# A change to a kernel

A Trainium2 kernel in Tile. Each change is traced through the code before it is run; then its result is given, and at the end why.

## The inputs

From the reference program:

~~~python
D_MODEL = 1024
BATCH = 1
SEQ = 512
DEPTH = 2
CHUNK = 64
NORM_EPS = 1e-6
FFN_HALF = 0.5
D_FF = 2816
A_HEAD_DIM = 64
A_WIDTH = D_MODEL // 2
A_HEADS = A_WIDTH // A_HEAD_DIM
W_LORA = 64
A_LORA = 64
G_LORA = 128
GN_EPS = 64e-5
A_PROJ = 3 * A_WIDTH + W_LORA + A_LORA + G_LORA
A_SPLITS = (A_WIDTH, 2 * A_WIDTH, 3 * A_WIDTH, 3 * A_WIDTH + W_LORA,
            3 * A_WIDTH + W_LORA + A_LORA)
B_WIDTH = D_MODEL // 2
B_BLOCKS = 8
B_BLOCK_DIM = B_WIDTH // B_BLOCKS
CONV_WIDTH = 4
LRU_C = 8.0
IN_PROJ = A_PROJ + 2 * B_WIDTH
C_HEAD_DIM = 64
C_HEADS = D_MODEL // C_HEAD_DIM
C_WIDTH = C_HEADS * C_HEAD_DIM
Q_BLOCK = 128
HEAD_DIM = 64
A_GROUPS = 4
A_WIDTH_2 = A_GROUPS * HEAD_DIM
A_CHUNK = 128
B_HEADS = 4
B_WIDTH_2 = B_HEADS * HEAD_DIM
RET_CHUNK = 128
ROPE_BASE = 10000.0
C_HEADS_2 = 8
C_KV_HEADS = 2
C_WIDTH_2 = C_HEADS_2 * HEAD_DIM
C_KV_WIDTH = C_KV_HEADS * HEAD_DIM
CMP_BLOCK = 32
CMP_STRIDE = 16
SEL_BLOCK = 64
N_SEL = 8
WINDOW = 512
CONV_WIDTH_2 = 3
def setup_inputs(seed=0):
    out = dict(first_inputs(seed))
    for name, value in second_inputs(seed + 1).items():
        if name != "x":
            out[name + "_2"] = value
    return out
def setup_inputs(seed=0):
    import zlib
    import numpy as np
    out = dict(_drawn_inputs(seed))
    spreads = {}
    factors = {'l0_k_k': 3.532, 'l0_gate_a_b': 8.0, 'l0_gate_x_b': 8.0}
    for name, (base, spread) in spreads.items():
        noise = np.random.default_rng([zlib.crc32(name.encode()), seed]).standard_normal(out[name].shape)
        drawn = base * np.exp(spread * noise) if base else spread * noise
        out[name] = __import__('jax').numpy.asarray(drawn.astype(out[name].dtype))
    for name, factor in factors.items():
        out[name] = (out[name] * factor).astype(out[name].dtype)
    return out
~~~

## The kernel

This version passes the check below. Parts that the changes do not touch are left out, as marked.

~~~python
from contextlib import ExitStack
import numpy as np
import concourse.bass as bass
import concourse.tile as tile
from concourse import mybir
from concourse._compat import with_exitstack
F32 = mybir.dt.float32
F32R = mybir.dt.float32r
AF = mybir.ActivationFunctionType
ALU = mybir.AluOpType
ADD, SUB, MUL, MAX, MIN = ALU.add, ALU.subtract, ALU.mult, ALU.max, ALU.min
P = 128
T = 512
D = 1024
DFF = 2816
# ... lines 16 to 22 stand in the diff
def shape_tables():
    tabs = {}
    i = np.arange(P)
    tabs["ident"] = np.eye(P)
# ... lines 27 to 42 left out
    return off, np.concatenate(parts, axis=1).astype(np.float32)
# ... lines 44 to 46 left out
    same = i[:, None] // 64 == i[None, :] // 64
# ... lines 48 to 59 left out
def hybrid_tables():
    f = np.float32
    i = np.arange(P)
    half = 32
# ... lines 64 to 76 left out
    neg = np.where(i[None, :] <= i[:, None], 0.0, -1e30)
    ok = [(np.arange(32)[None, :] * 16 + 31 <= (i + P * j)[:, None]) & (np.arange(32)[None, :] < 31)
          for j in range(NTT)]
    tab = np.concatenate([cos, sin] + dec + [zeta] + xi + [perm, neg]
# ... lines 81 to 87 left out
class Net:
    def __init__(self, ctx, tc, t):
        self.tc, self.nc, self.t = tc, tc.nc, t
        self.pool = ctx.enter_context(tc.tile_pool(name="sb", bufs=1))
        self.psum = ctx.enter_context(tc.tile_pool(name="ps", bufs=8, space=bass.MemoryType.PSUM))
# ... lines 93 to 95 left out
    def name(self, p):
        self.n += 1
        return f"{p}{self.n}"
    def A(self, dt=F32):
        return self.pool.tile([P, T], dt, name=self.name("a"), tag="A", bufs=A_BUFS)
    def W(self, kind, dt):
# ... lines 102 to 108 stand in the diff
        o, n = CONST_OFF[name]
        return self.consts[:, o:o + n]
    def act(self, out, in_, func, bias=0.0, scale=1.0):
        self.nc.scalar.activation(out, in_, func, bias=bias, scale=scale)
    def tt(self, out, a, b, op):
        self.nc.vector.tensor_tensor(out, a, b, op=op)
    def stt(self, out, a, s, b, op0, op1):
        self.nc.vector.scalar_tensor_tensor(out, a, s, b, op0=op0, op1=op1)
    def ts(self, out, a, s1, op0, s2=None, op1=None):
        if op1 is None:
            self.nc.vector.tensor_scalar(out, a, s1, None, op0=op0)
        else:
            self.nc.vector.tensor_scalar(out, a, s1, s2, op0=op0, op1=op1)
    def mm(self, out, lhsT, rhs, start=True, stop=True, skip=False):
        self.nc.tensor.matmul(out, lhsT, rhs, start=start, stop=stop, skip_group_check=skip)
    def split(self, src):
        hi, lo = self.A(F32R), self.A(F32R)
        self.nc.scalar.copy(hi, src)
        self.tt(lo, src, hi.bitcast(F32), SUB)
        return hi, lo
# ... lines 129 to 134 stand in the diff
            r = ap.shape[0]
            lo = 0
            while lo < r:
                take = min(r - lo, P - n)
# ... lines 139 to 148 left out
        work, base = [], 0
# ... lines 150 to 156 left out
    def fill_cols(self, dst, parts, n, base):
        st = self.pool.tile([P, P], F32, name=self.name("cst"), tag="cst", bufs=4)
        for name, ap, lo, take, at in parts:
            self.nc.sync.dma_start(st[at:at + take, :], ap[lo:lo + take, :])
        ps = self.PS()
        self.nc.tensor.transpose(ps[:, :n], st[:n, :], self.const("ident")[:n, :n])
        self.nc.vector.tensor_copy(dst[:, base:base + n], ps[:, :n])
        for name, ap, lo, take, at in parts:
# ... lines 165 to 167 left out
    def col(self, name, i=0, n=1):
        dst, o = self.cols[name]
        return dst[:, o + i:o + i + n]
    def wsplit(self, w, k0, nk, segs, rows=None, pairs=False):
        ncols = sum(n for _, n in segs)
        m = nk * ncols
        raw = self.W("r", F32)
        rv = raw[:, :m].rearrange("p (k c) -> p k c", k=nk)
        o = 0
        for c0, n in segs:
            if rows is None:
                self.nc.sync.dma_start(
                    rv[:, :, o:o + n],
                    w[k0 * P:(k0 + nk) * P, c0:c0 + n].rearrange("(k p) c -> p k c", p=P))
            else:
                for ps, src in rows(w, k0, nk, c0, n):
                    self.nc.sync.dma_start(rv[ps, :, o:o + n], src)
            o += n
        hi, lo = self.W("h", F32R), self.W("l", F32R)
        if pairs:
            parts = []
            for g in range(2):
                src = raw[:, :m].rearrange("p (k g r d) -> p g k r d", g=2, r=4, d=64)[:, g]
                dst = [z[:, :m].rearrange("p (k r g d) -> p g k r d", g=2, r=4, d=64)[:, g] for z in (hi, lo)]
                parts.append((src, dst[0], dst[1]))
        else:
            parts = [(raw[:, :m], hi[:, :m], lo[:, :m])]
        for src, h_, l_ in parts:
            self.nc.scalar.copy(h_, src)
            self.tt(l_, src, h_.bitcast(F32), SUB)
        self.background()
        return (hi[:, :m].rearrange("p (k c) -> p k c", k=nk),
                lo[:, :m].rearrange("p (k c) -> p k c", k=nk))
# ... lines 201 to 203 left out
    def chunks(self, w, segs, kt, kc=4, rows=None, pairs=False):
        for k0 in range(0, kt, kc):
            nk = min(kc, kt - k0)
            parts = [self.wsplit(w, k0, nk, [seg], rows, pairs) for seg in segs]
            yield [(k0 + k, [(hi[:, k, n * P:(n + 1) * P], lo[:, k, n * P:(n + 1) * P])
                             for seg, (hi, lo) in zip(segs, parts) for n in range(seg[1] // P)])
                   for k in range(nk)]
    def all_chunks(self, *args, **kw):
        return [x for part in self.chunks(*args, **kw) for x in part]
    def three(self, out, w, x, sl, first, last):
        self.mm(out, w[0], x[0][:, sl], first, False)
        self.mm(out, w[0], x[1][:, sl], False, False)
        self.mm(out, w[1], x[0][:, sl], False, last)
    def gemm(self, w, segs, rhs, kc=4, **kw):
        kt = len(rhs)
        psl = [self.PS() for _, n in segs for _ in range(n // P)]
        for part in self.chunks(w, segs, kt, kc, **kw):
            for n, ps in enumerate(psl):
                for k, tiles in part:
                    self.three(ps, tiles[n], rhs[k], FULL, k == 0, k == kt - 1)
        return psl
    def by_halves(self, w, segs, rhs, **kw):
        kt = len(rhs)
        ws = list(self.all_chunks(w, segs, kt, **kw))
        for sl in HALVES:
            psl = [self.PS() for _ in ws[0][1]]
            for k, tiles in ws:
                for ps, wt in zip(psl, tiles):
                    self.three(ps[:, :256], wt, rhs[k], sl, k == 0, k == kt - 1)
            yield sl, psl
    def opening(self, start, rhs):
# ... lines 235 to 242 stand in the diff
            for k, tiles in ws:
                for ps, wt in zip(psl, tiles):
                    self.three(ps[:, sl], wt, rhs[k], sl, k == 0, k == KD - 1)
            yield psl
    def gemm_tok(self, w, segs, rhs):
        kt = len(rhs)
        ncols = sum(n for _, n in segs)
        psl = [self.PS() for _ in range(NTT)]
        kc = 1024 // ncols
        for k0 in range(0, kt, kc):
            nk = min(kc, kt - k0)
            hi, lo = self.wsplit(w, k0, nk, segs)
            for j in range(NTT):
                js = slice(j * P, (j + 1) * P)
                for k in range(nk):
                    xh, xl = rhs[k0 + k]
                    first, last = (k0 + k == 0), (k0 + k == kt - 1)
                    self.mm(psl[j][:, :ncols], xh[:, js], hi[:, k, :], first, False)
# ... lines 261 to 266 stand in the diff
            for j in range(acc.shape[1] // P):
                self.mm(ps[:, n:n + 1], acc[:, j * P:(j + 1) * P], self.const("inv_d"))
# ... lines 269 to 275 left out
        ps = self.token_sums([acc], ps)
# ... lines 277 to 285 left out
        ps = ps[:, :n * P]
# ... lines 287 to 298 left out
        rows = []
# ... lines 300 to 324 left out
    def stats(self):
# ... lines 326 to 328 left out
        ps = self.PS()
        r = self.rstd(acc, 1e-6, ps)
        R = self.A()
# ... lines 332 to 354 left out
        ys, acc = [], None
# ... lines 356 to 362 left out
        nxt = []
        last = self.by_halves(w, [(full * P, nl * P)], rhs, kc=8 // nl)
        first = self.opening(start, nxt)
# ... lines 366 to 384 left out
    def tail(self, last, first, statistics, operands):
# ... lines 386 to 389 left out
        R = statistics(sl, psl)
# ... lines 391 to 396 left out
        steps = [(0, 2), (2, 1), (3, 1)] + [(b, 2) for b in range(4, KF, 2)]
        hid, last = [], None
# ... lines 399 to 408 left out
        held = {}
# ... lines 410 to 421 left out
        hid = self.hidden(self.t[p + "_w_in"], rhs, psl, evacuate, stats)
# ... lines 423 to 425 left out
        ps = self.PS()
# ... lines 427 to 459 left out
    def mixer0(self, rhs, psl, feed, start):
        nc, t = self.nc, self.t
        L = "l0_"
        tab = [self.A() for _ in range(4)]
# ... lines 464 to 489 left out
        _, R = self.stats()
        lo, glo, k0, k1 = shifted(6, 2, psl=psl)
# ... lines 492 to 517 left out
        rs = self.head_rsqrt(sqs, "blkind", 1e-24, MAX)
# ... lines 519 to 524 left out
        bc = lambda m: m.unsqueeze(1).to_broadcast([P, 4, P])
        v4 = lambda z: z.rearrange("p (q t) -> p q t", t=P)
        v3 = lambda z: z.rearrange("p (c t) -> p c t", t=64)
        q4 = [slice(i * P, (i + 1) * P) for i in range(4)]
        H = [self.pool.tile([P, 1024], F32, name=self.name("h"), tag="H", bufs=2) for _ in range(2)]
# ... lines 530 to 533 left out
                nc.tensor.transpose(ps[:, q4[j]], src[:, q4[j]], self.const("ident"))
# ... lines 535 to 574 left out
        def unit(p, h, at, rt_, bt, kt, at_t):
# ... lines 576 to 590 left out
                nc.tensor.transpose(ps[:, q4[q]], W[:, q4[q]], self.const("ident"))
            X, Z = self.A(), self.A()
# ... lines 593 to 597 left out
            for l in range(1, 6):
# ... lines 599 to 615 left out
                X, Z = Xn, Zn
# ... lines 617 to 688 left out
        rs = self.head_rsqrt(sqs, "blkind_64", 64e-5, ADD)
        mix = []
# ... lines 691 to 706 left out
        for nm in ("gate_a_w", "gate_x_w"):
# ... lines 708 to 720 left out
        us, as_ = [], []
# ... lines 722 to 765 left out
        for ps in self.gemm(w, [(i * 2 * P, 2 * P)], rhs):
# ... lines 767 to 770 left out
    def softplus_neg(self, lam, scale):
        S = lambda: self.S(4)
        ab, e, den, z, z2, acc, mx = S(), S(), S(), S(), S(), S(), S()
        self.act(ab, lam, AF.Abs)
        self.act(e, ab, AF.Exp, scale=-1.0)
# ... lines 776 to 790 left out
    def mixer1(self, rhs, psl, feed, start):
# ... lines 792 to 794 left out
        qk, v = {}, {}
        def query(ps, scale):
            o = self.A()
# ... lines 798 to 827 stand in the diff
            for u in range(2):
                us = slice(u * 256, u * 256 + 256)
                j = 2 * jj + u
                self.act(o[:, us], ps[:, us], AF.Identity, scale=r[:, j:j + 1])
                v[b, j] = o[:, us]
        held = {}
        first = [products(0, jj) for jj in range(2)]
        for part in first:
            next(part)
        r, R = self.stats()
        for part in first:
            next(part, None)
        for p in range(2):
            for i in range(2):
                qk[p, i] = query(psl[2 * i + p], 1.0 if i else 0.125)
# ... lines 843 to 853 stand in the diff
                ["q6", "v3"], ["k6", "w3"], ["q7"], ["k7"], [], []]
        mix = []
        heads = [(p, h) for p in range(KD) for h in range(2)]
        def work(s):
            return [project(int(n), "qk".index(kind)) if kind in "qk" else products(int(n), "vw".index(kind))
                    for kind, n in (more[s] if s < len(more) else [])]
        before, atts, units = None, [], work(0)
# ... lines 861 to 867 stand in the diff
                    next(unit, None)
            if before:
                atts.append(next(before))
            if now:
# ... lines 872 to 875 left out
            if len(atts) == 2:
# ... lines 877 to 881 left out
                hi, lo = self.A(F32R), self.A(F32R)
                nc.scalar.copy(hi, out)
                self.tt(lo, out, hi.bitcast(F32), SUB)
                mix.append((hi, lo))
# ... lines 886 to 892 stand in the diff
        order = (3, 2, 1, 0)
        hs = slice(h * 64, h * 64 + 64)
        ps = [self.PS(), self.PS(), self.PS()]
# ... lines 896 to 902 stand in the diff
        for x in (1, 2, 0):
            n = wid[x]
# ... lines 905 to 931 left out
        held = {}
# ... lines 933 to 957 left out
        gs, bs = self.S(8), self.S(8)
# ... lines 959 to 963 left out
    def post_ln(self, w, rhs, l, gate, ln, nxt, start, rows=None):
# ... lines 965 to 995 left out
        first = self.opening(start, nxt_rhs)
# ... lines 997 to 1019 left out
        def operands(sl, RM):
            for k in range(KD):
# ... lines 1022 to 1033 left out
                self.act(self.x[k][:, sl], d, AF.Identity, scale=self.col(f"{ln}_g{l}", k),
                         bias=self.col(f"{ln}_b{l}", k))
        return nxt_rhs, self.tail(last, first, statistics, operands)
    def conv_ffn(self, l, rhs, psl, nxt, start):
# ... lines 1038 to 1053 left out
        hid = self.hidden(t["w_up"][l], rhs, psl, evacuate)
        return self.post_ln(t["w_down"][l], hid, l, 40, "ln2", nxt, start)
    def hybrid(self, l, rhs, first, nxt, start):
        nc, t = self.nc, self.t
        w = t["w_in2"][l]
        tab = [self.A() for _ in range(5)]
        for i in range(5):
# ... lines 1061 to 1115 stand in the diff
            b3 = lambda z: z.unsqueeze(2).to_broadcast([P, 4, 64])
            m, q, r = self.S(4), self.S(4), self.S(4)
            o, sq = self.A(), self.A()
            o, sq = o[:, :256], sq[:, :256]
            nc.vector.tensor_reduce(m, v3(vg[j]), axis=mybir.AxisListType.X, op=ADD)
            self.ts(m, m, 1.0 / 64, MUL)
            self.tt(v3(o), v3(vg[j]), b3(m), SUB)
            self.act(sq, o, AF.Square)
            nc.vector.tensor_reduce(q, v3(sq), axis=mybir.AxisListType.X, op=ADD)
# ... lines 1125 to 1134 stand in the diff
                for h in range(2):
                    g = 2 * p + h
                    self.mm(ps[h * 64:h * 64 + 64, j * P:(j + 1) * P], vn[j][:, g * 64:g * 64 + 64],
                            wst[:, g * P:(g + 1) * P])
            y = self.A()
# ... lines 1140 to 1147 stand in the diff
        pr = self.PS()
        self.mm(pr, tab[4][:, :P], a)
        self.tt(o, a, tab[0], MUL)
# ... lines 1151 to 1173 stand in the diff
            for j in range(NTT):
                nc.tensor.transpose(ps[:, q4[j]], k[:, q4[j]], self.const("ident"))
            kt = self.A()
            nc.scalar.copy(kt, ps)
            sc = []
            for h in range(2):
                hs = slice(h * 64, h * 64 + 64)
                ps = self.PS()
                for j in range(NTT):
                    self.mm(ps[:, q4[j]], k[hs, q4[j]], q[hs, q4[j]])
# ... lines 1184 to 1189 stand in the diff
                self.tt(vz[:, :P], vr[j][:, p * P:(p + 1) * P], zeta[:, p * P:(p + 1) * P], MUL)
                for h in range(2):
                    hs = slice(h * 64, h * 64 + 64)
                    self.mm(kv[hs, j * 64:j * 64 + 64], kt[:, j * P + h * 64:j * P + h * 64 + 64],
                            vz[:, h * 64:h * 64 + 64])
            st = self.A()
            nc.vector.tensor_copy(st[:, :64], kv[:, :64])
            for j in range(1, NTT - 1):
                for h in range(2):
# ... lines 1199 to 1204 stand in the diff
                    hs = slice(h * 64, h * 64 + 64)
                    self.mm(ps[hs, q4[j]], vr[j][:, p * P + h * 64:p * P + h * 64 + 64], sc[h][:, q4[j]],
                            j == 0, False)
                    if j:
                        self.mm(ps[hs, q4[j]], st[hs, j * 64 - 64:j * 64], qx[hs, q4[j]], False, j == NTT - 1)
# ... lines 1210 to 1215 stand in the diff
            self.mm(ps, self.const("blk_64"), outs[p])
            d, s_ = self.A(), self.A()
            self.tt(d, outs[p], ps, SUB)
# ... lines 1219 to 1349 stand in the diff
          "c_w1_k", "c_w2_k", "c_pos_v", "c_w1_v", "c_w2_v", "w_out", "ln1_g", "ln1_b", "w_up", "conv_w",
          "conv_b", "w_down", "ln2_g", "ln2_b"]
RENAMED = {"w_in": "w_in2", "w_out": "w_out2"}
def column_entries(t):
    flat = lambda a: a.rearrange("(a b) -> a b", b=P)
    first, e, late = [], [], []
# ... lines 1356 to 1372 left out
def program(ctx, tc, t, out):
    net = Net(ctx, tc, t)
    net.load_consts()
    first, then, late = column_entries(t)
# ... lines 1377 to 1379 left out
    net.bg = net.load_cols(then) + net.load_cols(late)
    starts = {f: net.ffn_start(t[f + "_w_in"]) for f in FFNS}
# ... lines 1382 to 1388 stand in the diff
    opening = net.opening(starts["l0_ffn1"], rhs := [])
    next(opening)
# ... lines 1391 to 1421 left out
~~~

## The check

Each version is built for the chip and then run in the instruction-level simulator with its race detector on. The run must end, and the outputs must be finite and agree with the reference within bounds. A version can fail by a data race, a semaphore race, a deadlock, NaN or inf, wrong values, a read of memory that it has not written, or a refusal by the build. The simulator fills memory that was never written with NaN and refuses most reads of bytes that still belong to an earlier tile. Tile gives a tile its slot at its first write; tiles of one tag take their slots in the order in which the code first writes them, while other ready work may be reordered; a deadlock over slots is found when the kernel is built. The race detector takes semaphore waits and drains, with what follows from them, as order. Queue order serves between TensorE's matmuls and transposes, except in the row-tile case below; on another engine it does not order a compute instruction's write after an earlier compute instruction's read, whatever the distance. It also counts as data races, when nothing orders them, two engines on one PSUM bank and 32-partition quadrant, reads included; two matmuls from different row tiles of one tiling mode into one bank and quadrant; and two Pool instructions in which different Q7 cores both read or both write the same 16 partitions, the cores being counted from each operand's start partition. A wait on an engine's compute instruction covers its earlier compute instructions. Most reads of SBUF or PSUM bytes last written under another tensor's name are refused, padding included.

## Change 1, to the kernel above

~~~diff
--- before.py
+++ after.py
@@ -16,7 +16,7 @@
 KD = D // P
 KF = DFF // P
 NTT = T // P
-A_BUFS = 70
+A_BUFS = 69
 W_BUFS = {"r": 3, "h": 4, "l": 4}
 HALVES = (slice(0, 256), slice(256, 512))
 FULL = slice(0, T)
@@ -102,7 +102,7 @@
         return self.pool.tile([P, 1024], dt, name=self.name("w" + kind), tag="w" + kind,
                               bufs=W_BUFS[kind])
     def S(self, n):
-        return self.pool.tile([P, n], F32, name=self.name("s"), tag=f"s{n}", bufs=4)
+        return self.pool.tile([P, n], F32, name=self.name("s"), tag=f"s{n}", bufs=12 if n <= 8 else 4)
     def PS(self):
         return self.psum.tile([P, T], F32, name=self.name("p"), tag="ps", bufs=8)
     def const(self, name):
@@ -129,6 +129,14 @@
     def load_consts(self):
         self.consts = self.pool.tile([P, CONST.shape[1]], F32, name="consts")
         self.nc.sync.dma_start(self.consts, self.t["consts"])
+        self.masks = self.pool.tile([P, 3 * P], mybir.dt.bfloat16, name="masks")
+        self.nc.gpsimd.memset(self.masks, 0.0)
+        self.nc.vector.tensor_copy(self.masks[:, :P], self.const("ident"))
+        for i, op in ((1, ALU.is_gt), (2, ALU.is_ge)):
+            m = self.masks[:, i * P:(i + 1) * P]
+            step = 1 if i == 1 else -1
+            self.nc.gpsimd.affine_select(m, m, pattern=[[step, P]], compare_op=op, fill=-1e30, base=0,
+                                         channel_multiplier=-step)
     def load_cols(self, entries):
         groups, cur, n = [], [], 0
         for name, ap in entries:
@@ -235,8 +243,8 @@
         if start is None:
             while True:
                 yield []
-        w, segs, kc = start
-        ws = list(self.all_chunks(w, segs, KD, kc))
+        w, segs, kc, *pairs = start
+        ws = list(self.all_chunks(w, segs, KD, kc, pairs=bool(pairs)))
         yield None
         psl = [self.PS() for _ in ws[0][1]]
         for sl in HALVES:
@@ -261,6 +269,28 @@
                     self.mm(psl[j][:, :ncols], xh[:, js], lo[:, k, :], False, False)
                     self.mm(psl[j][:, :ncols], xl[:, js], hi[:, k, :], False, last)
         return psl
+    def tok_weights(self, w, c0):
+        return [self.wsplit(w, k0, 4, [(c0, 256)]) for k0 in (0, 4)]
+    def tok_pair(self, ws, rhs, jj):
+        ps = self.PS()
+        for k in range(KD):
+            hi, lo = ws[k // 4]
+            xh, xl = rhs[k]
+            for u in range(2):
+                js = slice((2 * jj + u) * P, (2 * jj + u + 1) * P)
+                us = slice(u * 256, u * 256 + 256)
+                self.mm(ps[:, us], xh[:, js], hi[:, k % 4, :], k == 0 and u == 0, False, True)
+                self.mm(ps[:, us], xh[:, js], lo[:, k % 4, :], False, False, True)
+                self.mm(ps[:, us], xl[:, js], hi[:, k % 4, :], False, k == KD - 1, True)
+            if k == 3:
+                yield ps
+    def column_tile(self, w, c0, rhs):
+        ps = self.PS()
+        for part in self.chunks(w, [(c0, P)], KD, kc=8):
+            for k, (tile_,) in part:
+                self.three(ps, tile_, rhs[k], FULL, k == 0, k == KD - 1)
+                if k == 3:
+                    yield ps
     def token_sums(self, accs, ps):
         n = 0
         for acc in accs:
@@ -798,30 +828,14 @@
             self.stt(o, ps, scale, R, MUL, MUL)
             return o
         def project(p, i):
-            ps = self.PS()
-            for half in self.chunks(w, [(i * D + p * P, P)], KD, kc=8):
-                for k, (tile_,) in half:
-                    self.three(ps, tile_, rhs[k], FULL, k == 0, k == KD - 1)
-                    if k == 3:
-                        yield
+            for ps in self.column_tile(w, i * D + p * P, rhs):
+                yield
             qk[p, i] = query(ps, 1.0 if i else 0.125)
-        def weights(b):
-            return [self.wsplit(w, k0, 4, [(2 * D + b * 256, 256)]) for k0 in (0, 4)]
         def products(b, jj):
             if jj == 0:
-                held[b] = weights(b)
-            ps = self.PS()
-            for k in range(KD):
-                hi, lo = held[b][k // 4]
-                xh, xl = rhs[k]
-                for u in range(2):
-                    js = slice((2 * jj + u) * P, (2 * jj + u + 1) * P)
-                    us = slice(u * 256, u * 256 + 256)
-                    self.mm(ps[:, us], xh[:, js], hi[:, k % 4, :], k == 0 and u == 0, False, True)
-                    self.mm(ps[:, us], xh[:, js], lo[:, k % 4, :], False, False, True)
-                    self.mm(ps[:, us], xl[:, js], hi[:, k % 4, :], False, k == KD - 1, True)
-                if k == 3:
-                    yield
+                held[b] = self.tok_weights(w, 2 * D + b * 256)
+            for ps in self.tok_pair(held[b], rhs, jj):
+                yield
             values(b, jj, ps)
         def values(b, jj, ps):
             o = self.A()
@@ -843,11 +857,6 @@
         consts = [self.A(F32R) for _ in range(1)]
         tri, low = consts[0][:, :P], consts[0][:, P:2 * P]
         nc.vector.tensor_copy(consts[0][:, :256], self.consts[:, slice(CONST_OFF["tri"][0], CONST_OFF["tri"][0] + 256)])
-        bf = self.pool.tile([P, 256], mybir.dt.bfloat16, name="bf")
-        nc.vector.tensor_copy(bf[:, :P], self.const("ident"))
-        nc.vector.memset(bf[:, P:], 0.0)
-        nc.gpsimd.affine_select(bf[:, P:], bf[:, P:], pattern=[[1, P]], compare_op=ALU.is_gt, fill=-1e30,
-                                base=0, channel_multiplier=-1)
         self.tc.keep_in_program_order(nc.scalar.preload_act_table_set("natural_log_exp_and_others"))
         val = lambda p, j, h: v[p // 2, j][:, (p % 2) * P + h * 64:(p % 2) * P + h * 64 + 64]
         more = [["q2"], ["k2", "q3"], ["k3"], ["v1"], ["w1"], ["q4", "k4"], ["v2"], ["w2"], ["q5"], ["k5"],
@@ -861,7 +870,7 @@
         for s, (p, h) in enumerate(heads + [(None, None)]):
             now = None
             if p is not None:
-                now = self.stick(qk[p, 0], qk[p, 1], h, (tri, low), bf)
+                now = self.stick(qk[p, 0], qk[p, 1], h, (tri, low))
                 next(now)
                 for unit in units:
                     next(unit, None)
@@ -886,7 +895,7 @@
                 atts = []
             before = now
         return self.postnorm(t[L + "w_out"], mix, L + "mix_post_g", feed, start)
-    def stick(self, q, k, h, masks, bf):
+    def stick(self, q, k, h, masks):
         nc = self.nc
         wid = [512, 512, 256]
         view = lambda tl: [tl[0], tl[1][:, :384], tl[2][:, :256], tl[1][:, 384:]]
@@ -896,7 +905,7 @@
         z = view(ps)
         for i in (1, 3, 2, 0):
             self.mm(z[i], k[hs, i * P:(i + 1) * P], q[hs, i * P:], i != 3, False, True)
-            self.mm(z[i][:, :P], bf[:, :P], bf[:, P:], False, True, True)
+            self.mm(z[i][:, :P], self.masks[:, :P], self.masks[:, P:2 * P], False, True, True)
         yield
         sp = [self.A() for _ in range(3)]
         hi, lo = [self.A(F32R) for _ in range(3)], [self.A(F32R) for _ in range(3)]
@@ -1061,55 +1070,87 @@
             nc.sync.dma_start(tab[i], t["hybrid_tab"][:, i * T:(i + 1) * T])
         q4 = [slice(i * P, (i + 1) * P) for i in range(4)]
         v4 = lambda z: z.rearrange("p (q t) -> p q t", t=P)
-        bc4 = lambda m: m.unsqueeze(1).to_broadcast([P, 4, P])
-        us = []
-        for ps in first[:2]:
-            u = self.A()
-            self.act(u, ps, AF.Gelu_apprx_tanh)
-            us.append(u)
-        qk = [self.rotated(ps, 1.0, tab) for ps in first[2:]]
-        lng, lnb = self.A(), self.A()
-        for tile_, nm in ((lng, "a_ln_g"), (lnb, "a_ln_b")):
-            nc.gpsimd.dma_start(tile_[:, :256], t[nm][l:l + 1].rearrange("o g d -> o (g d)").to_broadcast([P, 256]))
+        w1 = []
+        for nm in "kv":
+            w1.append(self.W("r", F32).rearrange("p (j e) -> p j e", e=64))
+            nc.sync.dma_start(w1[-1], t["c_w1_" + nm][l].rearrange("(j p) e -> p j e", p=P))
+        w2 = self.A()
+        nc.gpsimd.dma_start(w2[0:64, 0:64], t["c_w2_k"][l])
+        nc.gpsimd.dma_start(w2[64:128, 0:64], t["c_w2_v"][l])
+        ln = self.A()
+        for i, nm in enumerate(("a_ln_g", "a_ln_b")):
+            nc.gpsimd.dma_start(ln[:, i * 256:i * 256 + 256],
+                                t[nm][l:l + 1].rearrange("o g d -> o (g d)").to_broadcast([P, 256]))
         bs = self.A()
         for g in range(4):
             nc.gpsimd.dma_start(bs[(g % 2) * 64:(g % 2) * 64 + 64, (g // 2) * P:(g // 2 + 1) * P],
                                 t["a_bs"][l, g:g + 1, :].to_broadcast([64, P]))
         ws = self.A()
         nc.gpsimd.dma_start(v4(ws), t["a_ws"][l].rearrange("g t s -> t g s"))
-        ps = self.PS()
-        for g in range(4):
-            nc.tensor.transpose(ps[:, q4[g]], ws[:, q4[g]], self.const("ident"))
-        wst = self.A()
-        nc.scalar.copy(wst, ps)
-        nc.gpsimd.affine_select(v4(wst), v4(wst), pattern=[[0, 4], [1, P]], compare_op=ALU.is_ge, fill=0.0,
-                                base=0, channel_multiplier=-1)
-        vg, vr, vs_, vw, gt = [], [], [], [], []
-        for ps in self.gemm_tok(w, [(256, 256), (1024, 256)], rhs):
+        q = []
+        for ps in first:
+            q.append(self.A())
+            self.ts(q[-1], ps, 0.125, MUL)
+        st = []
+        for i in range(2):
+            for ps in self.column_tile(w, 2048 + i * P, rhs):
+                pass
+            st.append(self.shifted_pairs(ps))
+        kk = []
+        for c0 in (2304, 2560):
+            for ps in self.column_tile(w, c0, rhs):
+                pass
+            kk.append(self.A())
+            nc.scalar.copy(kk[-1], ps)
+        hid = self.compressed(l, st, w1)
+        us, vg = [], []
+        for i in range(2):
+            for ps in self.column_tile(w, i * P, rhs):
+                pass
+            us.append(self.A())
+            self.act(us[-1], ps, AF.Gelu_apprx_tanh)
+        half = self.tok_weights(w, 256)
+        for jj in range(2):
+            for ps in self.tok_pair(half, rhs, jj):
+                pass
             o = self.A()
-            self.act(o[:, :256], ps[:, :256], AF.Gelu_apprx_tanh)
-            nc.scalar.copy(o[:, 256:], ps[:, 256:])
-            vg.append(o[:, :256])
-            vr.append(o[:, 256:])
+            self.act(o, ps, AF.Gelu_apprx_tanh)
+            vg += [o[:, :256], o[:, 256:]]
+        kc, vz = self.compressed_heads(hid, w2)
+        vals, gt = [], []
         for ps in self.gemm_tok(w, [(2432, 128), (2688, 152)], rhs):
             o = self.A()
             nc.scalar.copy(o[:, :256], ps[:, :256])
             self.act(o[:, 256:280], ps[:, 256:280], AF.Tanh, scale=0.5)
             self.ts(o[:, 256:280], o[:, 256:280], 0.5, MUL, 0.5, ADD)
-            vs_.append(o[:, :P])
-            vw.append(o[:, P:2 * P])
+            vals.append((o[:, :P], o[:, P:2 * P]))
             gt.append(o[:, 256:280])
-        mix = self.gating(l, us, vg, lng, lnb, wst, bs)
-        mix += self.retention(l, w, rhs, qk, vr, tab)
-        mix += self.nsa(l, w, rhs, vs_, vw, gt, tab)
+        mix = []
+        def others():
+            yield from self.retention(l, w, rhs, tab, mix)
+            yield from self.gating(us, vg, ln, ws, bs, mix)
+        rest = others()
+        y = self.nsa(q, kk, vals, gt, kc, vz, tab, lambda: next(rest, None))
+        for _ in rest:
+            pass
         def rows(w_, k0, nk, c0, n):
             if k0 == 0:
-                return [(slice(0, P), w_[0:nk * P, c0:c0 + n].rearrange("(k p) c -> p k c", p=P))]
+                v = w_[0:nk * P, c0:c0 + n].rearrange("(k p) c -> p k c", p=P)
+                return [(slice(0, P), v)]
             v = w_[T:2 * T, c0:c0 + n].rearrange("(g r d) c -> g d r c", g=2, r=4)
             return [(slice(g * 64, g * 64 + 64), v[g]) for g in range(2)]
-        return self.post_ln(t["w_out2"][l], mix, l, 16, "ln1", nxt, start, rows)
-    def gating(self, l, us, vg, lng, lnb, wst, bs):
+        return self.post_ln(t["w_out2"][l], mix[2:] + mix[:2] + y, l, 16, "ln1", nxt, start, rows)
+    def gating(self, us, vg, ln, ws, bs, mix):
         nc = self.nc
+        ps = self.PS()
+        for g in range(4):
+            nc.tensor.transpose(ps[:, g * P:(g + 1) * P], ws[:, g * P:(g + 1) * P], self.const("ident"))
+        wst = self.A()
+        nc.scalar.copy(wst, ps)
+        wv = wst.rearrange("p (q t) -> p q t", t=P)
+        nc.gpsimd.affine_select(wv, wv, pattern=[[0, 4], [1, P]], compare_op=ALU.is_ge, fill=0.0,
+                                base=0, channel_multiplier=-1)
+        yield
         vn = []
         for j in range(NTT):
             v3 = lambda z: z.rearrange("p (g d) -> p g d", d=64)
@@ -1125,10 +1166,10 @@
             self.ts(q, q, 1.0 / 64, MUL, 1e-5, ADD)
             nc.gpsimd.tensor_tensor(r, q, self.const("mhalf")[:, :4], op=ALU.pow)
             self.tt(v3(o), v3(o), b3(r), MUL)
-            self.tt(o, o, lng[:, :256], MUL)
-            self.tt(o, o, lnb[:, :256], ADD)
+            self.tt(o, o, ln[:, :256], MUL)
+            self.tt(o, o, ln[:, 256:], ADD)
             vn.append(o)
-        out = []
+            yield
         for p in range(2):
             ps = self.PS()
             for j in range(NTT):
@@ -1140,8 +1181,8 @@
             yv = lambda z: z.rearrange("p (q t) -> p q t", t=P)
             self.tt(yv(y), yv(ps), bs[:, p * P:(p + 1) * P].unsqueeze(1).to_broadcast([P, 4, P]), ADD)
             self.tt(y, y, us[p], MUL)
-            out.append(self.split(y))
-        return out
+            mix.append(self.split(y))
+            yield
     def rotated(self, ps, scale, tab):
         a, o = self.A(), self.A()
         self.act(a, ps, AF.Identity, scale=scale)
@@ -1151,23 +1192,32 @@
         self.tt(a, pr, tab[1], MUL)
         self.tt(o, o, a, ADD)
         return o
-    def retention(self, l, w, rhs, qk, vr, tab):
+    def retention(self, l, w, rhs, tab, mix):
         nc = self.nc
         q4 = [slice(i * P, (i + 1) * P) for i in range(4)]
         v4 = lambda z: z.rearrange("p (q t) -> p q t", t=P)
         bc4 = lambda m: m.unsqueeze(1).to_broadcast([P, 4, P])
         dec = tab[2]
         zeta, xi = tab[3][:, :256], [tab[3][:, 256:384], tab[3][:, 384:]]
-        qk = qk + [self.rotated(ps, 0.125, tab) for ps in self.gemm(w, [(768, 256)], rhs)]
-        sg = []
-        for ps in self.gemm(w, [(1280, 256)], rhs):
-            th, o = self.A(), self.A()
-            self.act(th, ps, AF.Tanh, scale=0.5)
-            self.stt(o, th, 1.0, ps, ADD, MUL)
-            sg.append(o)
+        qk, vr, sg = {}, [], []
+        def rotated(i, p):
+            for ps in self.column_tile(w, 512 + i * 256 + p * P, rhs):
+                yield
+            qk[i, p] = self.rotated(ps, 0.125 if i else 1.0, tab)
+        yield from rotated(0, 0)
+        yield from rotated(1, 0)
+        half = self.tok_weights(w, 1024)
+        for jj in range(2):
+            for ps in self.tok_pair(half, rhs, jj):
+                yield
+            o = self.A()
+            nc.scalar.copy(o, ps)
+            vr += [o[:, :256], o[:, 256:]]
+        yield from rotated(0, 1)
+        yield from rotated(1, 1)
         outs = []
         for p in range(2):
-            q, k = qk[p], qk[2 + p]
+            q, k = qk[0, p], qk[1, p]
             qx = self.A()
             self.tt(v4(qx), v4(q), bc4(xi[p]), MUL)
             ps = self.PS()
@@ -1184,6 +1234,7 @@
                 o = self.A()
                 self.tt(v4(o), v4(ps), bc4(dec[:, q4[2 * p + h]]), MUL)
                 sc.append(o)
+            yield
             kv = self.PS()
             for j in range(NTT - 1):
                 vz = self.A()
@@ -1199,6 +1250,13 @@
                     hs = slice(h * 64, h * 64 + 64)
                     self.stt(st[hs, j * 64:j * 64 + 64], st[hs, j * 64 - 64:j * 64], CHUNK_DECAY[2 * p + h],
                              kv[hs, j * 64:j * 64 + 64], MUL, ADD)
+            yield
+            for ps in self.column_tile(w, 1280 + p * P, rhs):
+                yield
+            th, g_ = self.A(), self.A()
+            self.act(th, ps, AF.Tanh, scale=0.5)
+            self.stt(g_, th, 1.0, ps, ADD, MUL)
+            sg.append(g_)
             ps = self.PS()
             for j in range(NTT):
                 for h in range(2):
@@ -1210,6 +1268,7 @@
             o = self.A()
             nc.vector.tensor_copy(o, ps)
             outs.append(o)
+            yield
         ds, sqs = [], []
         for p in range(2):
             ps = self.PS()
@@ -1219,131 +1278,174 @@
             self.act(s_, d, AF.Square)
             ds.append(d)
             sqs.append(s_)
+        yield
         rs = self.head_rsqrt(sqs, "blkind_64", 1e-5, ADD)
-        res = []
         for p in range(2):
             o = ds[p]
             self.stt(o, o, self.col(f"b_gn_g{l}", p), rs[p], MUL, MUL)
             self.ts(o, o, self.col(f"b_gn_b{l}", p), ADD, 0.5, MUL)
             self.tt(o, o, sg[p], MUL)
-            res.append(self.split(o))
-        return res
-    def compress(self, l, w, rhs, c0, nm):
-        nc, t = self.nc, self.t
-        ps = self.gemm(w, [(c0, P)], rhs, kc=8)[0]
-        st = [self.A(), self.A()]
+            mix.append(self.split(o))
+        yield
+    def shifted_pairs(self, ps):
+        st = self.pool.tile([P, 1024], F32, name=self.name("st"), tag="H", bufs=2).rearrange("p (g t) -> p g t", g=2)
         for g in range(2):
             gs = slice(g * 64, g * 64 + 64)
-            nc.vector.tensor_copy(st[g][0:64, :], ps[gs, :])
-            nc.scalar.copy(st[g][64:128, :T - 1], ps[gs, 1:])
-        w1 = self.pool.tile([P, 1024], F32, name=self.name("w1"), tag="H", bufs=2)
-        w1v = w1.rearrange("p (j e) -> p j e", e=64)
-        nc.sync.dma_start(w1v, t["c_w1_" + nm][l].rearrange("(j p) e -> p j e", p=P))
-        ph, pc = self.PS(), self.PS()
+            self.nc.vector.tensor_copy(st[0:64, g, :], ps[gs, :])
+            self.nc.scalar.copy(st[64:128, g, :T - 1], ps[gs, 1:])
+        return st
+    def compressed(self, l, st, w1):
+        pb = self.A()
+        for i, nm in enumerate("kv"):
+            for u in range(2):
+                pr = self.A().rearrange("p (j e) -> p j e", e=64)
+                self.nc.gpsimd.tensor_tensor(
+                    pr, w1[i][:, u * 8:u * 8 + 8, :],
+                    self.col(f"c_pos_{nm}{l}", u * 8, 8).unsqueeze(2).to_broadcast([P, 8, 64]), op=MUL)
+                o = u * P + i * 64
+                self.nc.vector.tensor_reduce(pb[:, o:o + 64], pr.rearrange("p j e -> p e j"),
+                                             axis=mybir.AxisListType.X, op=ADD)
+        ps = self.PS()
+        for u in range(2):
+            self.mm(ps[:, 0:1], pb[:, u * P:u * P + P], self.const("ones")[:, :1], u == 0, u == 1)
+        bias = self.S(4)
+        self.nc.vector.tensor_copy(bias[:, 0:1], ps[:, 0:1])
+        ph = self.PS()
         for j in range(16):
-            self.mm(pc[:64, 0:1], w1v[:, j, :], self.col(f"c_pos_{nm}{l}", j), j == 0, j == 15)
-        bias = self.S(4)
-        nc.vector.tensor_copy(bias[:64, 0:1], pc[:64, 0:1])
+            for i in range(2):
+                self.mm(ph[i * 64:i * 64 + 64, :62].rearrange("p (g c) -> p g c", g=2), w1[i][:, j, :],
+                        st[i][:, :, 2 * j:2 * j + 481:16], j == 0, j == 15, True)
         hid = self.S(64)
+        self.act(hid[:, :62], ph[:, :62], AF.Gelu_apprx_tanh, bias=bias[:, 0:1])
+        return hid
+    def compressed_heads(self, hid, w2):
+        nc = self.nc
+        kc, ps = self.A(), self.PS()
+        nc.gpsimd.memset(kc[:, :32], 0.0)
+        vz, pv = self.A(), self.PS()
+        nc.gpsimd.memset(vz, 0.0)
         for g in range(2):
-            for j in range(16):
-                self.mm(ph[:64, g * 32:g * 32 + 31], w1v[:, j, :],
-                        st[g][:, 2 * j:2 * j + 481:16], j == 0, j == 15)
-            self.act(hid[:64, g * 32:g * 32 + 31], ph[:64, g * 32:g * 32 + 31], AF.Gelu_apprx_tanh,
-                     bias=bias[:64, 0:1])
-        return hid
-    def nsa(self, l, w, rhs, vs_, vw, gt, tab):
-        nc, t = self.nc, self.t
-        q4 = [slice(i * P, (i + 1) * P) for i in range(4)]
-        neg, cadd, cmul = tab[4][:, P:2 * P], tab[4][:, 2 * P:3 * P], tab[4][:, 3 * P:]
-        hk = self.compress(l, w, rhs, 2048, "k")
-        hv = self.compress(l, w, rhs, 2176, "v")
-        w2 = self.A()
-        nc.gpsimd.dma_start(w2[0:64, 0:64], t["c_w2_k"][l])
-        nc.gpsimd.dma_start(w2[0:64, 64:128], t["c_w2_v"][l])
-        kc, ps = self.A(), self.PS()
-        nc.vector.memset(kc[:, :32], 0.0)
-        for g in range(2):
-            self.mm(ps[g * 64:g * 64 + 64, :31], w2[0:64, 0:64], hk[:64, g * 32:g * 32 + 31])
+            cs = slice(g * 31, g * 31 + 31)
+            self.mm(ps[g * 64:g * 64 + 64, :31], w2[0:64, 0:64], hid[0:64, cs])
+            for r in range(4):
+                self.mm(pv[r * 32:r * 32 + 31, g * 64:g * 64 + 64], hid[64:128, cs], w2[64:128, 0:64])
         nc.vector.tensor_copy(kc[:, :31], ps[:, :31])
-        vz, ps = self.A(), self.PS()
-        nc.gpsimd.memset(vz, 0.0)
-        for r in range(4):
-            for g in range(2):
-                self.mm(ps[r * 32:r * 32 + 31, g * 64:g * 64 + 64], hv[:64, g * 32:g * 32 + 31],
-                        w2[0:64, 64:128])
         vzv = vz.rearrange("p (g r d) -> p g r d", g=2, r=4)
         for r in range(4):
             rs = slice(r * 32, r * 32 + 31)
-            nc.vector.tensor_copy(vzv[rs, :, r, :], ps[rs, :P].rearrange("p (g d) -> p g d", g=2))
-        kk = []
-        for c0 in (2304, 2560):
-            ps = self.gemm(w, [(c0, P)], rhs, kc=8)[0]
-            o = self.A()
-            nc.scalar.copy(o, ps)
-            kk.append(o)
-        q = []
-        for ps in self.gemm(w, [(1536, T)], rhs, kc=2, pairs=True):
-            o = self.A()
-            self.act(o, ps, AF.Identity, scale=0.125)
-            q.append(o)
-        ys = [self.A() for _ in range(4)]
-        r3 = lambda z: z.rearrange("p (r n) -> p r n", r=4)
+            nc.vector.tensor_copy(vzv[rs, :, r, :], pv[rs, :P].rearrange("p (g d) -> p g d", g=2))
+        return kc, vz
+    def nsa(self, q, kk, vals, gt, kc, vz, tab, fill):
+        nc = self.nc
         X = mybir.AxisListType.X
-        for i in range(NTT):
-            out = self.PS()
+        q4 = [slice(i * P, (i + 1) * P) for i in range(4)]
+        group = [slice(0, 64), slice(64, 128)]
+        cadd, cmul = tab[4][:, 2 * P:3 * P], tab[4][:, 3 * P:]
+        gates = [z.rearrange("p (h b) -> p b h", b=3) for z in gt]
+        y = [(self.A(F32R), self.A(F32R)) for _ in range(4)]
+        def scores(i, b, g):
+            n = (i + 1) * P
+            per = T // n
+            tiles = []
+            for r0 in range(0, 4, per):
+                ps = self.PS()
+                for u in range(per):
+                    o = u * n
+                    self.mm(ps[:, o:o + n], q[r0 + u][group[g], q4[i]], kk[b][group[g], :n], u == 0, False, True)
+                    self.mm(ps[:, o + n - P:o + n], self.masks[:, :P], self.masks[:, 2 * P:], False, True, True)
+                tiles.append((r0, per, ps))
+            return tiles
+        def weights(i, b, g, tiles):
+            n = (i + 1) * P
+            nm, sm, probs = self.S(4), self.S(4), []
+            for r0, per, ps in tiles:
+                nc.vector.tensor_reduce(nm[:, r0:r0 + per], ps[:, :per * n].rearrange("p (r n) -> p r n", r=per),
+                                        axis=X, op=MAX, negate=True)
+                pr = self.A()
+                for u in range(per):
+                    r = r0 + u
+                    probs.append(pr[:, u * n:u * n + n])
+                    nc.scalar.activation(probs[r], ps[:, u * n:u * n + n], AF.Exp, bias=nm[:, r:r + 1],
+                                         accum_out=sm[:, r:r + 1])
+            nc.vector.reciprocal(sm, sm)
+            self.tt(sm, sm, gates[i][:, 1 + b, g * 4:g * 4 + 4], MUL)
+            for r in range(4):
+                self.ts(probs[r], probs[r], sm[:, r:r + 1], MUL)
+            return probs
+        def values(i, b, probs, out):
+            for kt in range(i + 1):
+                pts = []
+                for g in range(2):
+                    ps = self.PS()
+                    for r in range(4):
+                        nc.tensor.transpose(ps[:, q4[r]], probs[g][r][:, q4[kt]], self.const("ident"))
+                    pts.append(self.A())
+                    (nc.vector.tensor_copy if g else nc.scalar.copy)(pts[g], ps)
+                for g in range(2):
+                    self.mm(out[group[g], :], vals[kt][b][:, group[g]], pts[g], b == 0 and kt == 0, False, True)
+                yield
+        def blocks(i):
+            r3 = lambda z: z.rearrange("p (r n) -> p r n", n=32)
+            bc = lambda z: z.unsqueeze(2).to_broadcast([P, 8, 32])
+            mk = lambda m, n: m[:, i * 32:i * 32 + 32].unsqueeze(1).to_broadcast([P, n, 32])
+            pr, nm, sm = self.A()[:, :256], self.S(8), self.S(8)
             for g in range(2):
-                gs = slice(g * 64, g * 64 + 64)
-                gate = gt[i].rearrange("p (g r b) -> p g b r", g=2, b=3)[:, g]
                 ps = self.PS()
                 for r in range(4):
-                    self.mm(ps[:, r * 32:r * 32 + 32], q[r][gs, q4[i]], kc[gs, :32])
-                pr, nm, sm = self.A(), self.S(4), self.S(4)
-                pr = pr[:, :P]
-                mk = lambda m: m[:, i * 32:i * 32 + 32].unsqueeze(1).to_broadcast([P, 4, 32])
-                self.tt(r3(pr), r3(ps[:, :P]), mk(cadd), ADD)
-                nc.vector.tensor_reduce(nm, r3(pr), axis=X, op=MAX)
-                self.tt(r3(pr), r3(pr), nm.unsqueeze(2).to_broadcast([P, 4, 32]), SUB)
-                self.act(pr, pr, AF.Exp)
-                nc.vector.tensor_reduce(sm, r3(pr), axis=X, op=ADD)
-                nc.vector.reciprocal(sm, sm)
-                self.tt(sm, sm, gate[:, 0, :], MUL)
-                self.tt(r3(pr), r3(pr), mk(cmul), MUL)
-                self.tt(r3(pr), r3(pr), sm.unsqueeze(2).to_broadcast([P, 4, 32]), MUL)
-                ps = self.PS()
-                nc.tensor.transpose(ps[:, :P], pr, self.const("ident"))
-                pt = self.A()
-                nc.vector.tensor_copy(pt[:, :P], ps[:, :P])
-                for r in range(4):
-                    self.mm(out[gs, q4[r]], vz[:, g * 256 + r * 64:g * 256 + r * 64 + 64], pt[:, :P],
-                            r == 0, False)
-                for b in range(2):
-                    n = (i + 1) * P
-                    probs, nm, sm = [], self.S(4), self.S(4)
-                    for r in range(4):
-                        ps = self.PS()
-                        self.mm(ps[:, :n], q[r][gs, q4[i]], kk[b][gs, :n])
-                        self.tt(ps[:, q4[i]], ps[:, q4[i]], neg, ADD)
-                        nc.vector.tensor_reduce(nm[:, r:r + 1], ps[:, :n], axis=X, op=MAX, negate=True)
-                        pr = self.A()
-                        nc.scalar.activation(pr[:, :n], ps[:, :n], AF.Exp, bias=nm[:, r:r + 1],
-                                             accum_out=sm[:, r:r + 1])
-                        probs.append(pr)
-                    nc.vector.reciprocal(sm, sm)
-                    self.tt(sm, sm, gate[:, 1 + b, :], MUL)
-                    for r in range(4):
-                        self.ts(probs[r][:, :n], probs[r][:, :n], sm[:, r:r + 1], MUL)
-                    for kt in range(i + 1):
-                        ps = self.PS()
-                        for r in range(4):
-                            nc.tensor.transpose(ps[:, q4[r]], probs[r][:, q4[kt]], self.const("ident"))
-                        pt = self.A()
-                        nc.any.tensor_copy(pt, ps)
-                        v = (vs_, vw)[b][kt][:, gs]
-                        self.mm(out[gs, :], v, pt, False, b == 1 and kt == i)
+                    self.mm(ps[:, r * 32:r * 32 + 32], q[r][group[g], q4[i]], kc[group[g], :32])
+                self.tt(r3(pr[:, g * P:g * P + P]), r3(ps[:, :P]), mk(cadd, 4), ADD)
+            nc.vector.tensor_reduce(nm, r3(pr), axis=X, op=MAX)
+            self.tt(r3(pr), r3(pr), bc(nm), SUB)
+            self.act(pr, pr, AF.Exp)
+            nc.vector.tensor_reduce(sm, r3(pr), axis=X, op=ADD)
+            nc.vector.reciprocal(sm, sm)
+            self.tt(sm, sm, gates[i][:, 0, :], MUL)
+            self.tt(r3(pr), r3(pr), mk(cmul, 8), MUL)
+            self.tt(r3(pr), r3(pr), bc(sm), MUL)
+            return pr
+        def finish(i, pr, out):
+            ps = self.PS()
+            for g in range(2):
+                nc.tensor.transpose(ps[:, g * P:g * P + P], pr[:, g * P:g * P + P], self.const("ident"))
+            pt = self.A()
+            nc.vector.tensor_copy(pt[:, :256], ps[:, :256])
             for r in range(4):
-                nc.any.tensor_copy(ys[r][:, q4[i]], out[:, q4[r]])
-        return [self.split(y) for y in ys]
+                for g in range(2):
+                    self.mm(out[group[g], q4[r]], vz[:, g * 256 + r * 64:g * 256 + r * 64 + 64],
+                            pt[:, g * P:g * P + P], False, r == 3, True)
+            for r in range(4):
+                hi, lo = y[r][0][:, q4[i]], y[r][1][:, q4[i]]
+                nc.scalar.copy(hi, out[:, q4[r]])
+                self.tt(lo, out[:, q4[r]], hi.bitcast(F32), SUB)
+        steps = [(i, b) for i in range(NTT) for b in range(2)]
+        before, out, cmp_ = None, None, None
+        for step in steps + [None]:
+            work = iter(())
+            if step:
+                tiles = scores(*step, 0)
+            if before:
+                i, b, probs = before
+                if b == 0:
+                    out = self.PS()
+                work = values(i, b, probs, out)
+                for _ in range((i + 2) // 2):
+                    next(work)
+            now = []
+            if step:
+                now.append(weights(*step, 0, tiles))
+                fill()
+                tiles = scores(*step, 1)
+            for _ in work:
+                pass
+            if step:
+                now.append(weights(*step, 1, tiles))
+            if before and before[1] == 1:
+                finish(before[0], cmp_, out)
+            if step and step[1] == 1:
+                cmp_ = blocks(step[0])
+            fill()
+            before = (*step, now) if step else None
+        return y
 FIRST_ROWS = ["mu", "w0", "a0", "k_k", "k_a", "lnx_g", "lnx_b", "conv_b", "gate_a_b", "gate_x_b", "lambda"]
 FFNS = ["l0_ffn1", "l0_ffn2", "l1_ffn1", "l1_ffn2"]
 SECOND = ["c", "w_ada", "b_ada", "w_in", "a_ln_g", "a_ln_b", "a_ws", "a_bs", "b_gn_g", "b_gn_b", "c_pos_k",
@@ -1382,7 +1484,7 @@
     starts["l0_mix"] = t["l0_w_in"], [(6 * 256, 256), (2 * 256, 256)], 4
     starts["l1_mix"] = t["l1_w_qkv"], [(0, 256), (D, 256)], 4
     for l in range(2):
-        starts["hybrid", l] = t["w_in2"][l], [(0, 256), (512, 256)], 4
+        starts["hybrid", l] = t["w_in2"][l], [(1536, T)], 2, True
         starts["conv", l] = net.ffn_start(t["w_up"][l])
     def into(name):
         return net.feed_gain(name + "_pre_g"), starts[name]
~~~

### Trace

1. Hunks in order.
   - `A_BUFS` goes from 70 to 69. `S` gets 12 buffers for n <= 8.
   - `self.masks` (bf16, 3 x 128 columns) replaces `bf`.
   - `opening` passes `pairs`.
   - `tok_weights`, `tok_pair` and `column_tile` are factored out, and mixer1 uses them.
   - `hybrid` is reordered: `w1` sits in tag `wr`, and the `q` projection comes from the opening.
   - `gating` and `retention` become generators.
   - `shifted_pairs` (tag `H`), `compressed`, `compressed_heads` and a pipelined `nsa` are new.
   - The hybrid start becomes `[(1536, T)], 2, True`.

2. Masks. For i=1 the pattern step is 1 and the multiplier -1, so col - p > 0 keeps 0, as `bf` had it. For i=2 the expression is p - col >= 0, so keys up to the query keep 0. That is `neg` in query-row layout. Memset, identity copy and both selects precede every read under the name `masks`. Closed.

3. Opening. `kc` = 2 over 8 k tiles gives four chunks of 2 x 512 = 1024 columns, so four `h` and four `l` tiles. `W_BUFS` has four each, and the old start also took 2 x 2. `(k g r d)` is 2 x 2 x 4 x 64 = 1024. Four PSUM tiles come out, one per r. The shapes agree.

4. Does holding `w1` in `wr` starve the splits? Two of three slots are held until `compressed`. Each `column_tile` needs one raw tile, released after its copy and subtract. The third slot serves them in turn.

5. `shifted_pairs` and `compressed`. The slice `2*j:2*j+481:16` has 31 entries. For j=15 the last index is 510, and the upper half is written through 510. `ph` has i=0 on partitions 0-63 and i=1 on 64-127, so the two starts clear different quadrants. `pb` columns are u*128 + i*64 + e; two matmuls over u give k bias on 0-63 and v bias on 64-127, matching `hid`. All of `hid[:, :62]` is written before its reads.

6. `compressed_heads`. `ps` takes only row tile 0-63, `pv` only 64-127, and they are separate tiles, hence separate banks. The g=1 start in `pv` clears bits but not the g=0 data, and nothing accumulates there. The Trainium skill's PSUM page says `first_mm` clears bits only. Partitions r*32+31 are not read from `pv`; `vz` holds zeros there.

7. `scores`. For n=256, per=2: u=0 starts; its mask matmul adds; u=1 has start false over cleared bits, so it overwrites, then its mask adds. The 64-row and 128-row matmuls into the bank are of different tiling modes, and TensorE order serves. `out` starts at b=0, kt=0 for each group's quadrants, and `finish` adds last. The values hold.

8. Output order. `mix` is filled with two retention pairs, then two gating pairs. `mix[2:] + mix[:2] + y` restores gating, retention, nsa. `for _ in rest` drains the generator.

9. PSUM count in program order: four score tiles, `out`, one tile held over a `column_tile` yield, and one or two transposes. At most eight. That fits, but leaves little room for running ahead.

10. A slots. Where is `self.x`? Its allocation is left out. By space: A 69 x 2 = 138 KiB, W 11 x 4 = 44, H 8, together 190 KiB; the old sum was 192. The eight [128, 512] fp32 tiles of `x` need 16 KiB. The old kernel would reach 208 KiB before `consts`, `cst` (2 KiB) and the columns. The Trainium skill's SBUF page gives about 208 KiB usable. So `x` most likely lies in tag A. This is an inference, not a printed line.

11. Live A tiles at step s=4, (i,b)=(2,0). x 8, rhs 16, tab[2..4] 3, ln/bs/ws 3, q 4, kk 2, us 2, vg 2, kc and vz 2, vals 4, y 8 (written from the first `finish`, s=2): 54. `rhs` is still needed by `column_tile(w, 1280 + p * P, rhs)`; `ws` and `ln` wait for gating.

12. Retention at that point. Fills come at 2s+1 and 2s+2, so eight have run; the eighth yield is after `st`. Live: two qk for p=1, vr 2, qx, sc 2, st: 8. Then `cmp_` 1 and the previous (1,1) probabilities, two tiles per group: 4. Total 67.

13. `weights(2, 0, 0)` has n=384, per=1, so four new tiles: 71 against 69. Can later transposes free the old probabilities first? They need PSUM. Two exps run and free two banks; `out`, the column tile, two unread g0 scores and four g1 scores then fill eight banks. The kt=1 transposes come after these in tag order, and their `pts` tiles come after the blocked A tiles. No release remains.

14. Later it is higher. At s=5, fill 11: 54, before 8, now 4, and retention 9 at the first `sc` (qk 2, vr 2, sg, outs, qx, kt, sc): 75. At s=6: 54 + 8 + 1 + 8 + 4 = 75. Without `x` in tag A these are 67, which fits 69. So the verdict hangs on step 10.

15. Other tags. `s4` with 12 buffers covers nm and sm of two groups, and `s8` serves nm and sm of `blocks`. Tag H holds the two `st` tiles. Growth from `S` and masks is under 2 KiB, which the removed A buffer returns.

16. Weighing. Arithmetic, masks, PSUM flags and row tiles close. The open place is slot liveness in the pipelined `nsa` beside retention. With `x` in tag A, as the space sum suggests, the fifth step's probabilities cannot get slots, and the build would find the cycle. If `x` is kept elsewhere, the peak of 67 lets it through. The forecast is a slot deadlock, with real doubt from the unseen allocation.

Verdict before the run: it deadlocks (chance of passing: 45 in 100).

### Result

The version deadlocked.

~~~text
DeadlockException: Deadlock detected!
Tile a3530_19203 (needed by I-19204, InstActivation from kernel.py::1368) is waiting for a slot of tag 'A' of pool 'sb' (bufs=69); all of that tag's slots are held by a13_101, a15_108, a17_115, a19_122, a21_129, a23_136, a25_143, a27_150, a3263_17566, a3264_17567, a3266_17574, a3267_17575, a3269_17582, a3270_17583, a3272_17590, a3273_17591, a3275_17598, a3276_17599, a3278_17606, a3279_17607, a3281_17614, a3282_17615, a3284_17622, a3285_17623, a3307_17955, a3308_17956, a3309_17957, a3313_17970, a3314_17973, a3315_17978, a3316_17980, a3317_17982, a3318_17984, a3319_17986, a3334_18091, a3339_1812 [cut]
Tile p3540_19245 (needed by I-19246, InstMatmult from kernel.py::1381) is waiting for a slot of tag 'ps' of pool 'ps' (bufs=8); all of that tag's slots are held by p3479_19006, p3520_19172, p3521_19175, p3532_19214, p3536_19233, p3537_19236, p3538_19239, p3539_19242.
Tile wh3776_20203 (needed by I-20205, InstTensorCopy from kernel.py::204) is waiting for a slot of tag 'wh' of pool 'sb' (bufs=4); all of that tag's slots are held by wh3626_19580, wh3762_20101, wh3765_20132, wh3773_20172.
Tile wr3809_20348 (needed by I-20349, InstDMACopy from kernel.py::192) is waiting for a slot of tag 'wr' of pool 'sb' (bufs=3); all of that tag's slots are held by wr3775_20200, wr3784_20243, wr3787_20273.
If the tiles on a line above must be live at the same time, raise bufs= for their tag or give some of them another tag.
  line 1520, in kernel: with tile.TileContext(nc) as tc:
~~~

## Trying a fix

Steps 10 to 13 found this. a13 to a27, held two layers on, are likely the eight `x` tiles; a3530 of tag `A` is one of the probabilities at (2, 0) that exceed `bufs=69`; p3540 of tag `ps` blocks the transposes that would free the old ones.

~~~diff
--- before.py
+++ after.py
@@ -1131,4 +1131,6 @@
             yield from self.gating(us, vg, ln, ws, bs, mix)
         rest = others()
+        for _ in range(9):
+            next(rest)
         y = self.nsa(q, kk, vals, gt, kc, vz, tab, lambda: next(rest, None))
         for _ in rest:
~~~

Nine units run first, so the fourteenth, which ends the last use of `rhs`, falls at s=2, before `y` takes eight slots. Sixteen slots are free before the wide probabilities; at s=6 38 + 13 + about 10 stay under 69. Until then the count stays near 60. PSUM order stays within eight, and fourteen of 23 units still run inside `nsa`. Left-out helpers and a race or wrong value hidden by the deadlock are the remaining risk. Chance of passing: 77 in 100.

The patched version passed the check.

The pass confirms that nine units run ahead clear the slot deadlock; it confirms no single count, and the patched version was not run on a chip. The patch cures the fault by ending the last use of `rhs` before `y` fills. It gives up the overlap of those nine units with `nsa`. That `x` holds the oldest slots, and the totals with the left-out `head_rsqrt`, rest on unprinted lines.

## Why change 1 failed

The rule is the one the check states: a tile takes its slot at its first write, and tiles of one tag are first written in code order; it keeps the slot until its last use. In straight code such as this kernel's, with no Tile loop, `If` or block, if the tiles live in program order fit every tag, this cannot deadlock. Before the change `gating` and `retention` were traced whole before the loop of `nsa`, which used no `rhs`, and only one group's probabilities were live at a time.

On a chip. The build stops while the instructions are being ordered, so no program exists and nothing reaches a chip.

The trace in hindsight. Steps 11 to 13 decided it, and their 54, 67 and 71 recount exactly. Step 10 inferred from a space sum that `x` lies in tag `A`; the eight oldest holders support it, which settles the doubt of steps 14 and 16. The build stopped before the places of step 14, so its totals were not tested. The 75 at s=5 recounts. The 75 at s=6 is two too high: by then twelve units have run, and `dec` in `tab[2]` and `zeta` and `xi` in `tab[3]` have had their last use, which leaves 73. That is still over 69. Step 9's bound of eight banks in program order also holds, but the banks held at the stop are another set: two group 0 scores whose exponentials could not run stand where step 9 has transposes. The patched version bears the liveness account out, since it changes only when the units of `rest` run.

To carry over. When a change interleaves generators or pipelines steps, add up the tiles of each tag live at the widest step, here where `per` falls to 1. Then check whether the tiles that would free a slot need PSUM banks held by the waiting work.
